# Encoder layer with gated depthwise convolution, neighbourhood attention and squared-ReLU MLP

A Trainium2 kernel in Tile, and a series of changes to it. Each change is traced through the code, then its result is given.

The kernel walks one list of steps: projection groups from `SEQ`, output groups from `OUT`, then the MLP chunks. Weights stream through `WR` and are split into high and low float32r parts in `WH` and `WL` (or, where `res` is given, in `UH`/`UL` or `Ah`/`Al`), and each product with them is the sum of three matmuls that leaves out low times low. Attention heads and some normalisations and activation splits are functions hung on step numbers: `bg_pe` functions are emitted before a step's matmuls and `bg` functions after them, while convolution taps and the convolution's layer norm are drained from `queue` by a cost model. Under `tc.manual_schedule()` the emission order of this loop is the program order, and Tile derives the semaphores from it. `M`, `S`, `U`, `G` and the `X` tiles are reused from phase to phase, so correctness rests on each writer being emitted before its reader and after the previous reader.

## The reference

~~~python
import jax, jax.numpy as jnp
from jax import lax
import numpy as np
D_MODEL = 2048
BATCH = 1
SEQ = 512
DEPTH = 1
GRID_W = 64
MIX_WIDTH = D_MODEL
CONV_WIDTH = MIX_WIDTH // 2
NA_HEADS = 16
NA_HEAD_DIM = (MIX_WIDTH - CONV_WIDTH) // NA_HEADS
NA_WIDTH = NA_HEADS * NA_HEAD_DIM
CONV_KERNEL = 31
WIN_ROWS_MAX = 8
WIN_COLS = 16
D_FF = 4 * D_MODEL
IN_COLS = 2 * CONV_WIDTH + 3 * NA_WIDTH
RMS_EPS = 1e-6
LN_EPS = 1e-5
NEG_INF = -1e30
kernel_name = "hybrid_conv_natten_encoder"
def rms_norm(x, g):
    xf = x.astype(jnp.float32)
    y = xf * lax.rsqrt(jnp.mean(xf * xf, axis=-1, keepdims=True) + RMS_EPS)
    return (y * g.astype(jnp.float32)).astype(x.dtype)
def layer_norm(x, g, b):
    xf = x.astype(jnp.float32)
    mu = jnp.mean(xf, axis=-1, keepdims=True)
    xc = xf - mu
    var = jnp.mean(xc * xc, axis=-1, keepdims=True)
    y = xc * lax.rsqrt(var + LN_EPS) * g.astype(jnp.float32) + b.astype(jnp.float32)
    return y.astype(x.dtype)
def conformer_conv_group(a, gate, w_dw, b_dw, ln_g, ln_b):
    u = a * jax.nn.sigmoid(gate)
    u = lax.conv_general_dilated(
        u, w_dw[:, None, :].astype(u.dtype),
        window_strides=(1,),
        padding=[(CONV_KERNEL // 2, CONV_KERNEL // 2)],
        dimension_numbers=("NWC", "WIO", "NWC"),
        feature_group_count=CONV_WIDTH,
    ) + b_dw.astype(u.dtype)
    return jax.nn.silu(layer_norm(u, ln_g, ln_b))
def neighbourhood_attention_group(q, k, v, rpb):
    B, T, _ = q.shape
    rows = T // GRID_W
    kr = min(WIN_ROWS_MAX, rows)
    r = np.arange(rows)
    c = np.arange(GRID_W)
    row_start = np.clip(r - kr // 2, 0, rows - kr)
    row_idx = row_start[:, None] + np.arange(kr)[None, :]
    col_start = np.clip(c - WIN_COLS // 2, 0, GRID_W - WIN_COLS)
    col_mask = (c[None, :] >= col_start[:, None]) & (c[None, :] < col_start[:, None] + WIN_COLS)
    dr = row_idx - r[:, None] + (WIN_ROWS_MAX - 1)
    dc = np.clip(c[None, :] - c[:, None], -(WIN_COLS - 1), WIN_COLS - 1) + (WIN_COLS - 1)
    bias = rpb[:, dr[:, None, :, None], dc[None, :, None, :]].astype(jnp.float32)
    def to_grid(t):
        return t.reshape(B, rows, GRID_W, NA_HEADS, NA_HEAD_DIM)
    qg, kg, vg = to_grid(q), to_grid(k), to_grid(v)
    k_rows = kg[:, row_idx]
    v_rows = vg[:, row_idx]
    s = jnp.einsum("brwhd,brkvhd->bhrwkv", qg, k_rows,
                   preferred_element_type=jnp.float32) * (NA_HEAD_DIM ** -0.5)
    s = jnp.where(col_mask[:, None, :], s + bias, NEG_INF)
    p = jax.nn.softmax(s.reshape(B, NA_HEADS, rows, GRID_W, kr * GRID_W), axis=-1)
    p = p.reshape(s.shape).astype(v.dtype)
    o = jnp.einsum("bhrwkv,brkvhd->brwhd", p, v_rows)
    return o.reshape(B, T, NA_WIDTH)
def setup_inputs(seed: int = 0) -> dict:
    key = jax.random.key(seed)
    ks = jax.random.split(key, 16)
    f32 = jnp.float32
    x = jax.random.normal(ks[0], (BATCH, SEQ, D_MODEL), f32)
    w_in = jax.random.normal(ks[1], (DEPTH, D_MODEL, IN_COLS), f32) * D_MODEL ** -0.5
    w_dw = jax.random.normal(ks[2], (DEPTH, CONV_KERNEL, CONV_WIDTH), f32) * CONV_KERNEL ** -0.5
    b_dw = jax.random.normal(ks[3], (DEPTH, CONV_WIDTH), f32) * 0.01
    conv_ln_g = 1.0 + 0.05 * jax.random.normal(ks[4], (DEPTH, CONV_WIDTH), f32)
    conv_ln_b = 0.01 * jax.random.normal(ks[5], (DEPTH, CONV_WIDTH), f32)
    rpb = 0.02 * jax.random.normal(ks[6], (DEPTH, NA_HEADS, 2 * WIN_ROWS_MAX - 1, 2 * WIN_COLS - 1), f32)
    w_out = jax.random.normal(ks[7], (DEPTH, MIX_WIDTH, D_MODEL), f32) * MIX_WIDTH ** -0.5
    w_up = jax.random.normal(ks[8], (DEPTH, D_MODEL, D_FF), f32) * D_MODEL ** -0.5
    w_down = jax.random.normal(ks[9], (DEPTH, D_FF, D_MODEL), f32) * D_FF ** -0.5
    pre_mix_g = 1.0 + 0.05 * jax.random.normal(ks[10], (DEPTH, D_MODEL), f32)
    post_mix_g = 1.0 + 0.05 * jax.random.normal(ks[11], (DEPTH, D_MODEL), f32)
    pre_mlp_g = 1.0 + 0.05 * jax.random.normal(ks[12], (DEPTH, D_MODEL), f32)
    post_mlp_g = 1.0 + 0.05 * jax.random.normal(ks[13], (DEPTH, D_MODEL), f32)
    return {"x": x, "w_in": w_in, "w_dw": w_dw, "b_dw": b_dw, "conv_ln_g": conv_ln_g,
            "conv_ln_b": conv_ln_b, "rpb": rpb, "w_out": w_out, "w_up": w_up, "w_down": w_down,
            "pre_mix_g": pre_mix_g, "post_mix_g": post_mix_g, "pre_mlp_g": pre_mlp_g,
            "post_mlp_g": post_mlp_g}
def reference(x, w_in, w_dw, b_dw, conv_ln_g, conv_ln_b, rpb, w_out, w_up, w_down,
              pre_mix_g, post_mix_g, pre_mlp_g, post_mlp_g):
    splits = [CONV_WIDTH, 2 * CONV_WIDTH, 2 * CONV_WIDTH + NA_WIDTH, 2 * CONV_WIDTH + 2 * NA_WIDTH]
    for l in range(DEPTH):
        h = rms_norm(x, pre_mix_g[l])
        proj = h @ w_in[l]
        a, gate, q, k, v = jnp.split(proj, splits, axis=-1)
        yc = conformer_conv_group(a, gate, w_dw[l], b_dw[l], conv_ln_g[l], conv_ln_b[l])
        ya = neighbourhood_attention_group(q, k, v, rpb[l])
        mix = jnp.concatenate([yc, ya], axis=-1) @ w_out[l]
        x = x + rms_norm(mix, post_mix_g[l])
        h = rms_norm(x, pre_mlp_g[l])
        f = jnp.square(jax.nn.relu(h @ w_up[l])) @ w_down[l]
        x = x + rms_norm(f, post_mlp_g[l])
    return x
_drawn_inputs = setup_inputs
def setup_inputs(seed=0):
    import zlib
    import numpy as np
    out = dict(_drawn_inputs(seed))
    spreads = {}
    factors = {'b_dw': 4.321, 'conv_ln_b': 7.182, 'rpb': 8.0}
    for name, (base, spread) in spreads.items():
        noise = np.random.default_rng([zlib.crc32(name.encode()), seed]).standard_normal(out[name].shape)
        drawn = base * np.exp(spread * noise) if base else spread * noise
        out[name] = __import__('jax').numpy.asarray(drawn.astype(out[name].dtype))
    for name, factor in factors.items():
        out[name] = (out[name] * factor).astype(out[name].dtype)
    return out
~~~

## The kernel

This version passes the check below.

~~~python
from contextlib import ExitStack
import numpy as np
import concourse.bass as bass
import concourse.tile as tile
from concourse import mybir
from concourse._compat import with_exitstack
from concourse.masks import make_identity
F32 = mybir.dt.float32
F32R = mybir.dt.float32r
AF = mybir.ActivationFunctionType
ALU = mybir.AluOpType
AX = mybir.AxisListType
P = 128
T = 512
D = 2048
KT = D // P
F = 4 * D
CW = 1024
HEADS = 16
HD = 64
GW = 64
ROWS = T // GW
CK = 31
TAPPAD = CK // 2
WC = 16
RMS_EPS = 1e-6
LN_EPS = 1e-5
NEG = -1e30
NCH = 8
FC = F // NCH
TAP = 0.78
TR = 5
PV = 3
OFF = 0.5
PERIOD = (7.0, 6.0, 8.0, 8.0)
LNC = 0.66
SLACK = 0.6
MARG = 2.5
START = (0, 1, 3, 4)
PBASE = (384, 0, 1024, 704)
PW = 1344
PK = 16 + 16 + 8 + 8 + 8 + 8 * CK
SEQ = (("ag", 0), ("ag", 1), ("qk", 0), ("v", 0), ("ag", 2), ("qk", 1), ("v", 1), ("ag", 3),
       ("qk", 2), ("v", 2), ("qk", 3), ("v", 3))
YA, YC = tuple(range(8)), tuple(range(8, 16))
OUT = ((0, YA[:4] + YC, "part"), (1, YA[:6] + YC, "part"), (2, YA[:6] + YC + YA[6:], "full"),
       (0, YA[4:], "rest"), (1, YA[6:], "rest"), (3, YA, "open"), (3, YC, "seq"))
@with_exitstack
def encoder_layer(ctx, tc, xT, xp, wst, pk, gmix, gmlp, rawb, maskc, out):
    nc = tc.nc
    sb = ctx.enter_context(tc.tile_pool(name="sb", bufs=1))
    psp = ctx.enter_context(tc.tile_pool(name="ps", bufs=1, space=bass.MemoryType.PSUM))
    ctx.enter_context(tc.manual_schedule())
    Ah = sb.tile([P, KT, T], F32R, name="Ah")
    Al = sb.tile([P, KT, T], F32R, name="Al")
    M = sb.tile([P, 16, T], F32, name="M")
    S = sb.tile([P, 12, T], F32R, name="S")
    U = sb.tile([P, 2560], F32R, name="U")
    X = [sb.tile([P, D], F32, name=f"X{j}") for j in range(4)]
    G = sb.tile([P, D], F32, name="G")
    WR = [sb.tile([P, 1024], F32, name=f"WR{i}") for i in range(3)]
    WH = [sb.tile([P, 512], F32R, name=f"WH{i}") for i in range(4)]
    WL = [sb.tile([P, 512], F32R, name=f"WL{i}") for i in range(4)]
    PRM = sb.tile([P, PK], F32, name="PRM")
    ident = sb.tile([P, P], F32, name="ident")
    ones = sb.tile([P, 1], F32, name="ones")
    rb = sb.tile([P, T], F32, name="rb")
    junk = sb.tile([P, T], F32, name="junk")
    sm = sb.tile([P, 64], F32, name="sm")
    B = [psp.tile([P, 512], F32, name=f"B{i}") for i in range(8)]
    g1c = PRM[:, 0:16]
    g2c = PRM[:, 16:32]
    bdw = PRM[:, 32:40]
    lng = PRM[:, 40:48]
    lnb = PRM[:, 48:56]
    wdw = PRM[:, 56:56 + 8 * CK].rearrange("p (j d) -> p j d", d=CK)
    pp = X[0][:, 0:PW]
    vraw = X[1][:, 0:1024]
    comb = X[2][:, 0:768]
    mask = X[2][:, 768:1536]
    RAW = [X[2][:, 1536:1920], X[3][:, 0:384]]
    tmp = [X[0][:, 1344:1888], X[1][:, 1344:1888], X[3][:, 384:928], X[3][:, 928:1472]]
    up = [X[3][:, 1472:2016], G[:, 0:544], G[:, 544:1088], G[:, 1088:1632]]
    tl = [t[:, 0:T] for t in tmp]
    UH = [S[:, i, :] for i in range(8)]
    UL = [S[:, 8 + i, :] for i in range(4)] + [U[:, 512 * i:512 * i + 512] for i in range(4)]
    QH = [S[:, 0, :], S[:, 1, :]]
    QL = [S[:, 2, :], S[:, 3, :]]
    KH = [S[:, 4, :], S[:, 5, :]]
    KL = [S[:, 6, :], S[:, 7, :]]
    VH = [S[:, 8 + j // 2, 256 * (j % 2):256 * (j % 2) + 256] for j in range(4)]
    VL = [S[:, 10 + j // 2, 256 * (j % 2):256 * (j % 2) + 256] for j in range(4)]
    PTH = U[:, 0:1280]
    PTL = U[:, 1280:2560]
    f = lambda ap: ap.bitcast(F32)
    act = nc.scalar.activation
    V = nc.vector
    mm = nc.tensor.matmul
    clk = {"pe": 0.0, "dve": 0.0}
    def dv(c):
        clk["dve"] += c
    def copy(o, i, scale=1.0):
        act(o, i, AF.Copy, scale=scale)
    pieces = []
    ring = [0]
    blk = 0
    steps = []
    def add_pieces(n, per, width, gain=None, res=None):
        nonlocal blk
        first = len(pieces)
        for i in range(n):
            a = b = ring[0]
            if res is None:
                if width == 512:
                    a = (a + 1) // 2 * 2
                ring[0] = b = a + width // 256
            pieces.append(dict(blk=blk + i // per, off=(i % per) * width, w=width, a=a, b=b,
                               g=None if gain is None else g2c[:, i:i + 1],
                               res=None if res is None else (res[0][i], res[1][i])))
        blk += n // per
        return first
    loaded = [0]
    prepped = [0]
    def load_block(b):
        t = WR[b % 3]
        if b:
            nc.sync.dma_start(t, wst[b])
    def ensure_loaded(b):
        while loaded[0] <= min(b, nblk - 1):
            load_block(loaded[0])
            loaded[0] += 1
    def ahead(p):
        t = p
        while t + 1 < len(pieces) and pieces[t + 1]["res"] is None and pieces[t + 1]["b"] - pieces[p]["a"] <= 8:
            t += 1
        return t
    def ensure(p):
        while prepped[0] <= min(p, len(pieces) - 1):
            q = pieces[prepped[0]]
            ensure_loaded(q["blk"])
            raw = WR[q["blk"] % 3][:, q["off"]:q["off"] + q["w"]]
            if q["res"] is None:
                i, o = q["a"] // 2 % 4, q["a"] % 2 * 256
                h, l = WH[i][:, o:o + q["w"]], WL[i][:, o:o + q["w"]]
            else:
                h, l = q["res"]
            q["h"], q["l"] = h, l
            if q["g"] is None:
                copy(h, raw)
                V.tensor_tensor(l, raw, f(h), ALU.subtract)
            else:
                copy(h, raw, q["g"])
                V.scalar_tensor_tensor(l, raw, q["g"], f(h), ALU.mult, ALU.subtract)
            dv(0.6 * q["w"] / 512)
            prepped[0] += 1
            if prepped[0] == len(pieces) or pieces[prepped[0]]["blk"] != q["blk"]:
                ensure_loaded(q["blk"] + 3)
    for kind, gi in SEQ:
        fp = add_pieces(16, 4 if kind == "v" else 2, 256 if kind == "v" else 512)
        for k in range(16):
            steps.append(dict(kind=kind, gi=gi, k=k, p=fp + k, n=16, cost=1.3 if kind == "v" else 2.6))
    for gi, (nb, ks, mode) in enumerate(OUT):
        fp = add_pieces(len(ks), 2, 512, res=(UH, UL) if mode == "seq" else None)
        if mode == "seq":
            for j in range(4):
                steps.append(dict(kind="oseq", j=j, p=fp, n=4, k=j, cost=5.2))
        else:
            for i, kk in enumerate(ks):
                steps.append(dict(kind="out", nb=nb, mode=mode, gi=gi, kk=kk, k=i, p=fp + i, n=len(ks), cost=2.6))
    for c in range(NCH):
        for g in range(2):
            fp = add_pieces(16, 2, 512, gain=True)
            k0 = 0
            if c == 0 and g == 0:
                steps.append(dict(kind="up0", c=c, g=g, k=3, p=fp, n=16, cost=10.4))
                k0 = 4
            for k in range(k0, 16):
                steps.append(dict(kind="up", c=c, g=g, k=k, p=fp + k, n=16, cost=2.6))
        for nb in range(4):
            last = c == NCH - 1 and nb == 3
            fp = add_pieces(8, 2, 512, res=([Ah[:, i, :] for i in range(8)], [Al[:, i, :] for i in range(8)]) if last else None)
            if last:
                for j in range(4):
                    steps.append(dict(kind="dseq", c=c, nb=nb, j=j, k=j, p=fp, n=4, cost=5.2))
            else:
                for k in range(8):
                    steps.append(dict(kind="down", c=c, nb=nb, k=k, p=fp + k, n=8, cost=2.6))
    nblk = blk
    assert tuple(wst.shape) == (nblk, P, 1024)
    vt = []
    t = 0.0
    for s in steps:
        vt.append(t)
        t += s["cost"] / 2.6
    vt.append(t)
    def at(v):
        i = 0
        while vt[i] < v - 1e-6:
            i += 1
        return i
    def first(kind, **kw):
        for i, s in enumerate(steps):
            if s["kind"] == kind and all(s[a] == b for a, b in kw.items()):
                return i
        raise KeyError(kind)
    bg_pe, bg = {}, {}
    def on_pe(v, fn):
        bg_pe.setdefault(at(v), []).append(fn)
    def on(v, fn):
        bg.setdefault(at(v), []).append(fn)
    def rstd(ss, n, scale, eps, col):
        v = sm[:, col + 4:col + 4 + n]
        s_ = sm[:, col + 8:col + 8 + n]
        r = sm[:, col:col + n]
        V.tensor_scalar(v, ss, scale, eps, ALU.mult, ALU.add)
        act(s_, v, AF.Sqrt)
        V.reciprocal(r, s_)
        V.tensor_tensor(s_, r, r, ALU.mult)
        V.tensor_tensor(s_, s_, v, ALU.mult)
        V.tensor_scalar(s_, s_, -0.5, 1.5, ALU.mult, ALU.add)
        V.tensor_tensor(r, r, s_, ALU.mult)
        dv(0.5)
        return r
    def bcast(r4, bank):
        for j in range(4):
            mm(B[bank][:, P * j:P * j + P], r4[:, j:j + 1].to_broadcast([P, P]), ident, start=True, stop=True)
    def colsum(src, bank):
        for j in range(4):
            mm(B[bank][:, j:j + 1], src[:, P * j:P * j + P], ones, start=True, stop=True)
    xt_loaded = [0]
    def load_xT(b):
        if b:
            nc.scalar.dma_start(M[:, 2 * b:2 * b + 2, :], xT[b].rearrange("p (k t) -> p k t", k=2))
    a_done = [0]
    def a_prep(k):
        while a_done[0] <= min(k, KT - 1):
            i = a_done[0]
            copy(Ah[:, i, :], M[:, i, :], g1c[:, i:i + 1])
            V.scalar_tensor_tensor(Al[:, i, :], M[:, i, :], g1c[:, i:i + 1], f(Ah[:, i, :]), ALU.mult, ALU.subtract)
            dv(0.66)
            a_done[0] += 1
    nc.vector.memset(ones, 1.0)
    nc.vector.memset(f(WH[3]), 0.0)
    nc.gpsimd.dma_start(PRM[:, 0:32], pk[:, 0:32])
    nc.sync.dma_start(M[:, 0, :], xT[0][:, 0:512])
    nc.scalar.dma_start(WR[0][:, 0:512], wst[0][:, 0:512])
    nc.sync.dma_start(M[:, 1, :], xT[0][:, 512:1024])
    nc.sync.dma_start(WR[0][:, 512:1024], wst[0][:, 512:1024])
    copy(sm[:, 63:64], ones)
    for i in range(7):
        mm(B[7], WH[3][:, 0:P], WH[3], start=True, stop=True)
    load_xT(1)
    nc.scalar.dma_start(PRM[:, 32:], pk[:, 32:])
    for b in range(2, 8):
        on(b - 2, lambda b=b: load_xT(b))
    make_identity(nc, ident)
    def x_stat(k):
        a = tl[3]
        if k == 0:
            act(a, M[:, 0, :], AF.Square)
        else:
            act(tl[k % 3], M[:, k, :], AF.Square)
            nc.gpsimd.tensor_tensor(a, a, tl[k % 3], ALU.add)
    r1 = sm[:, 16:20]
    for k in range(16):
        on(max(0, k - 3), lambda k=k: x_stat(k))
    on_pe(14, lambda: colsum(tl[3], 7))
    def r1_b():
        bcast(r1, 4)
        act(rb, B[4], AF.Copy)
    on(14, lambda: rstd(B[7][:, 0:4], 4, 1.0 / D, RMS_EPS, 16))
    on_pe(15, r1_b)
    def attn_setup():
        nc.gpsimd.memset(pp, 0.0)
        for u in up:
            nc.gpsimd.memset(u, 0.0)
        nc.gpsimd.dma_start(mask, maskc)
    on(13, attn_setup)
    queue = []
    def grc(ap):
        return ap.rearrange("p (g r c) -> p g r c", g=8, r=8)
    def nat(ap):
        return ap.rearrange("p (r g c) -> p g r c", r=8, g=8)
    def evac_ag(gi):
        for i in range(4):
            V.tensor_tensor(tl[i], B[i], rb, ALU.mult)
            dv(0.6)
        for i in range(2):
            act(tl[2 + i], tl[2 + i], AF.Sigmoid)
        us = [up[2 * (gi % 2) + i] for i in range(2)]
        for i in range(2):
            nc.gpsimd.tensor_tensor(nat(us[i][:, TAPPAD:TAPPAD + T]), grc(tl[i]), grc(tl[2 + i]), ALU.mult)
        for d in range(CK):
            for i in range(2):
                j = 2 * gi + i
                src = us[i][:, d:d + T]
                if d == 0:
                    queue.append((0.35, lambda j=j, src=src: V.tensor_scalar(
                        M[:, j, :], src, wdw[:, j, 0:1], bdw[:, j:j + 1], ALU.mult, ALU.add)))
                else:
                    queue.append((TAP, lambda j=j, src=src, d=d: V.scalar_tensor_tensor(
                        M[:, j, :], src, wdw[:, j, d:d + 1], M[:, j, :], ALU.mult, ALU.add)))
        acc = M[:, 14, :]
        for i in range(2):
            j = 2 * gi + i
            a = M[:, 0, :] if j == 1 else acc
            if j:
                queue.append((0.0, lambda a=a, j=j: nc.gpsimd.tensor_tensor(acc, a, M[:, j, :], ALU.add)))
        if gi == 3:
            layer_norm()
    def layer_norm():
        acc, sq = M[:, 14, :], M[:, 15, :]
        mub = up[0][:, 0:T]
        rot = [up[1][:, 0:T], up[2][:, 0:T], up[3][:, 0:T]]
        mean = sm[:, 32:36]
        q = queue.append
        def sqr(j):
            if j == 0:
                act(sq, M[:, 0, :], AF.Square)
            else:
                t = rot[j % 3]
                act(t, M[:, j, :], AF.Square)
                nc.gpsimd.tensor_tensor(sq, sq, t, ALU.add)
        def center(j):
            V.tensor_tensor(M[:, j, :], M[:, j, :], mub, ALU.subtract)
            sqr(j)
        def fin(j):
            t = rot[j % 3]
            V.tensor_tensor(t, M[:, j, :], mub, ALU.mult)
            act(grc(M[:, j, :]), nat(t), AF.Silu, bias=lnb[:, j:j + 1], scale=lng[:, j:j + 1])
        q(("gap", 2))
        q((0.1, lambda: (colsum(acc, 7), V.tensor_scalar(mean, B[7][:, 0:4], 1.0 / CW, None, ALU.mult))))
        q(("gap", 1))
        q((0.0, lambda: (bcast(mean, 7), copy(mub, B[7]))))
        q(("gap", 1))
        for j in range(8):
            q((LNC, lambda j=j: center(j)))
        q(("gap", 4))
        q((0.5, lambda: (colsum(sq, 7), rstd(B[7][:, 0:4], 4, 1.0 / CW, LN_EPS, 36))))
        q(("gap", 1))
        q((0.0, lambda: (bcast(sm[:, 36:40], 7), copy(mub, B[7]))))
        q(("gap", 1))
        for j in range(8):
            q((LNC, lambda j=j: fin(j)))
    def evac_qk(gi):
        for i in range(4):
            V.tensor_tensor(tl[i], B[i], rb, ALU.mult)
            dv(0.6)
        if gi < 3:
            split_qk()
    def split_qk():
        hs = QH + KH
        ls = QL + KL
        for i in range(4):
            copy(hs[i], tl[i])
            V.tensor_tensor(ls[i], tl[i], f(hs[i]), ALU.subtract)
            dv(0.66)
    def split_v():
        for j in range(4):
            src = vraw[:, 256 * j:256 * j + 256]
            copy(VH[j], src)
            V.tensor_tensor(VL[j], src, f(VH[j]), ALU.subtract)
            dv(0.35)
    def evac_v(gi):
        if gi == 3:
            for j in range(4):
                copy(vraw[:, 256 * j:256 * j + 256], B[j][:, 0:256], r1[:, j:j + 1])
            return
        for j in range(4):
            copy(VH[j], B[j][:, 0:256], r1[:, j:j + 1])
            V.scalar_tensor_tensor(VL[j], B[j][:, 0:256], r1[:, j:j + 1], f(VH[j]), ALU.mult, ALU.subtract)
            dv(0.4)
    def load_raw(h):
        nc.gpsimd.dma_start(RAW[h % 2], rawb[h])
    def make_comb(h):
        r = RAW[h % 2]
        win = bass.AP(tensor=r.tensor, offset=r.offset, ap=[list(r.ap[0]), [64, 3], [1, 256]])
        nc.gpsimd.tensor_tensor(comb.rearrange("p (a b) -> p a b", a=3), win,
                                mask.rearrange("p (a b) -> p a b", a=3), ALU.add)
    def windows(pp):
        return bass.AP(tensor=pp.tensor, offset=pp.offset + 64, ap=[list(pp.ap[0]), [320, 4], [1, 256]])
    def att_scores(h):
        hl = h % 4
        pr, o = hl // 2, 64 * (hl % 2)
        for half in range(2):
            bank = B[4 + half]
            for sl, b in enumerate(((1, 0), (3, 2))[half]):
                dst = bank[:, 256 * sl:256 * sl + 256]
                tq = slice(P * b, P * b + P)
                ks = slice(64 * START[b], 64 * START[b] + 256)
                qh, ql = QH[pr][o:o + 64, tq], QL[pr][o:o + 64, tq]
                kh, kl = KH[pr][o:o + 64, ks], KL[pr][o:o + 64, ks]
                mm(dst, qh, kh, start=True, stop=False, skip_group_check=True)
                mm(dst, qh, kl, start=False, stop=False, skip_group_check=True)
                mm(dst, ql, kh, start=False, stop=True, skip_group_check=True)
        clk["pe"] += 1.3
    def att_soft1(h):
        w = windows(pp)
        for half in range(2):
            V.scalar_tensor_tensor(w[:, 2 * half:2 * half + 2, :], B[4 + half].rearrange("p (a b) -> p a b", a=2),
                                   HD ** -0.5, comb[:, 256 * (1 - half):256 * (1 - half) + 512].rearrange("p (a b) -> p a b", a=2),
                                   ALU.mult, ALU.add)
        V.tensor_reduce(sm[:, 48:52], w, AX.X, ALU.max, negate=True)
        dv(2.5)
    def att_exp(h):
        w = windows(pp)
        for i in range(4):
            act(w[:, i, :], w[:, i, :], AF.Exp, bias=sm[:, 48 + i:49 + i], accum_out=sm[:, 52 + i:53 + i])
    def att_norm(h):
        w = windows(pp)
        V.reciprocal(sm[:, 56:60], sm[:, 52:56])
        dv(0.1)
        for i in range(4):
            copy(w[:, i, :], w[:, i, :], sm[:, 56 + i:57 + i])
    TRB = (((0, 6), 0), ((0, 6), 0))
    def att_transpose(h):
        for bank, cols in ((6, (384, 0, 1088 + 128, 704 + 128)), (4, (512, 128, 960)), (5, (256, 1088, 704))):
            for i, c in enumerate(cols):
                nc.tensor.transpose(B[bank][:, P * i:P * i + P], pp[:, c:c + P], ident)
        clk["pe"] += 1.0
    def att_pt(h):
        for bank, o, n in ((6, 0, 512), (4, 512, 384), (5, 896, 384)):
            copy(PTH[:, o:o + n], B[bank][:, 0:n])
            V.tensor_tensor(PTL[:, o:o + n], B[bank][:, 0:n], f(PTH[:, o:o + n]), ALU.subtract)
        dv(1.6)
    def att_pv(h):
        pr = (h % 4) // 2
        vs = slice(P * pr, P * pr + P)
        lst = ((0, 0, 0, 256), (3, 256, 256, 256), (1, 512, 0, 384), (2, 896, 128, 384))
        first_ = True
        for kt, o, q0, n in lst:
            for a, b in ((VH, PTH), (VH, PTL), (VL, PTH)):
                mm(B[7][:, q0:q0 + n], a[kt][:, vs], b[:, o:o + n], start=first_,
                   stop=(kt == 2 and a is VL), skip_group_check=True)
                first_ = False
        clk["pe"] += 1.6
    def att_out(h):
        o = 64 * (h % 2)
        act(M[o:o + 64, 8 + h // 2, :], B[7][o:o + 64, :], AF.Copy)
    def plan_attention():
        starts = {}
        e = [vt[first("v", gi=g, k=15)] + 0.5 for g in range(4)]
        period = PERIOD
        for h in range(HEADS):
            g = h // 4
            starts[h] = e[g] + OFF + period[g] * (h % 4)
            if h:
                starts[h] = max(starts[h], starts[h - 1] + TR + 1)
        on(starts[11] + 0.5, split_qk)
        on(starts[11] + TR + PV + 0.5, split_v)
        late = vt[first("out", gi=0, k=0)]
        assert starts[9] + TR + PV < late + 13 and starts[11] + TR + PV < late + 14
        assert starts[13] + TR + PV < late + 36 and starts[15] + TR + PV < late + 37
        for h in range(HEADS):
            v = starts[h]
            on(v - 4, lambda h=h: load_raw(h))
            on(max(v - 1, starts[h - 1] + 1 if h else 0), lambda h=h: make_comb(h))
            on_pe(v, lambda h=h: att_scores(h))
            on(v + 1, lambda h=h: att_soft1(h))
            on(v + 2, lambda h=h: att_exp(h))
            on(v + 3, lambda h=h: att_norm(h))
            tr = TR
            on_pe(v + tr, lambda h=h: att_transpose(h))
            on(v + tr, lambda h=h: att_pt(h))
            on_pe(v + tr + PV, lambda h=h: att_pv(h))
            on(v + tr + PV, lambda h=h: att_out(h))
    plan_attention()
    def mix_prep(kk):
        src = M[:, (kk + 8) % 16, :]
        copy(Ah[:, kk, :], src)
        V.tensor_tensor(Al[:, kk, :], src, f(Ah[:, kk, :]), ALU.subtract)
        dv(0.6)
    def flush():
        while queue:
            it = queue.pop(0)
            if it[0] != "gap":
                dv(it[0])
                it[1]()
    s0 = first("out", gi=0, k=0)
    for k in range(4):
        bg.setdefault(s0 + k - 7, []).append(lambda k=k: mix_prep(k))
    for k in range(8):
        bg.setdefault(s0 + 1 + k, []).append(lambda k=k: (flush(), mix_prep(8 + k)))
    for k in (4, 5):
        bg.setdefault(s0 + 9 + k, []).append(lambda k=k: mix_prep(k))
    for k in (6, 7):
        bg.setdefault(s0 + 30 + k, []).append(lambda k=k: mix_prep(k))
    def load_gains(src):
        nc.gpsimd.dma_start(G, bass.AP(tensor=src.tensor, offset=src.offset, ap=[[0, P], [1, D]]))
    def load_x():
        for j in range(4):
            nc.gpsimd.dma_start(X[j], xp[P * j:P * j + P])
    bg.setdefault(s0 + 14, []).append(lambda: load_gains(gmix))
    bg.setdefault(s0 + 38, []).append(load_x)
    ss = sm[:, 0:16]
    def evac_out(nb, mode, bank):
        gb = G[:, 512 * nb:512 * nb + 512]
        for j in range(4):
            m = M[:, 4 * nb + j, :]
            b = bank[j]
            if mode == "part":
                copy(m, b)
                continue
            if mode == "rest":
                V.tensor_tensor(m, b, m, ALU.add)
                b = m
            act(junk, b, AF.Square, accum_out=ss[:, 4 * j + nb:4 * j + nb + 1])
            if mode == "full":
                V.tensor_tensor(m, b, gb, ALU.mult)
            dv(0.6)
        if mode == "rest":
            for j in range(4):
                m = M[:, 4 * nb + j, :]
                nc.gpsimd.tensor_tensor(m, m, gb, ALU.mult)
    def tot_rstd(j, col):
        V.tensor_reduce(sm[:, 60 + j:61 + j], ss[:, 4 * j:4 * j + 4], AX.X, ALU.add)
        return rstd(sm[:, 60 + j:61 + j], 1, 1.0 / D, RMS_EPS, col)
    def oseq_post(j):
        act(junk, B[j], AF.Square, accum_out=ss[:, 4 * j + 3:4 * j + 4])
        V.tensor_tensor(M[:, 12 + j, :], B[j], G[:, 1536:2048], ALU.mult)
        if j in (1, 2):
            z_split(j - 1, (0, 1))
        r = tot_rstd(j, 20 if j % 2 else 32)
        add_scaled(j, r, (2, 3))
        for nb in (0, 1):
            xs = X[j][:, 512 * nb:512 * nb + 512]
            V.scalar_tensor_tensor(xs, M[:, 4 * nb + j, :], r, xs, ALU.mult, ALU.add)
        if j:
            z_split(j - 1, (2, 3) if j < 3 else range(4))
    def add_scaled(j, r, nbs):
        for nb in nbs:
            xs = X[j][:, 512 * nb:512 * nb + 512]
            copy(M[:, 4 * nb + j, :], M[:, 4 * nb + j, :], r)
            nc.gpsimd.tensor_tensor(xs, xs, M[:, 4 * nb + j, :], ALU.add)
    def z_transpose(j):
        for qd in range(4):
            for i in range(4):
                k = 4 * qd + i
                nc.tensor.transpose(B[4 + qd][:, P * i:P * i + P], X[j][:, P * k:P * k + P], ident)
        clk["pe"] += 1.6
    def z_split(j, qds):
        tk = slice(P * j, P * j + P)
        for qd in qds:
            src = B[4 + qd].rearrange("p (a b) -> p a b", a=4)
            hd = Ah[:, 4 * qd:4 * qd + 4, tk]
            copy(hd, src)
            V.tensor_tensor(Al[:, 4 * qd:4 * qd + 4, tk], src, f(hd), ALU.subtract)
    def x1_stat(j):
        act(M[:, j:16:4, :], X[j].rearrange("p (a b) -> p a b", a=4), AF.Square, accum_out=sm[:, j:j + 1])
    r2 = sm[:, 16:20]
    def r2_b():
        bcast(r2, 4)
        act(rb, B[4], AF.Copy)
    def evac_up(c, g):
        set_ = 4 * ((2 * c + g) % 2)
        for i in range(4):
            b = B[set_ + i]
            V.scalar_tensor_tensor(b, b, 0.0, rb, ALU.max, ALU.mult)
            act(b, b, AF.Square)
            copy(UH[4 * g + i], b)
            dv(0.6)
        for i in range(4):
            b = B[set_ + i]
            V.tensor_tensor(UL[4 * g + i], b, f(UH[4 * g + i]), ALU.subtract)
            dv(0.6)
    def evac_down(c, nb, set_):
        for j in range(4):
            m = M[:, 4 * nb + j, :]
            if c == 0:
                copy(m, B[set_ + j])
            else:
                V.tensor_tensor(m, B[set_ + j], m, ALU.add)
                dv(0.6)
            if c == NCH - 1:
                act(junk, m, AF.Square, accum_out=ss[:, 4 * j + nb:4 * j + nb + 1])
        if c == NCH - 1:
            for j in range(4):
                m = M[:, 4 * nb + j, :]
                nc.gpsimd.tensor_tensor(m, m, G[:, 512 * nb:512 * nb + 512], ALU.mult)
    def dseq_post(j, set_):
        m = M[:, 12 + j, :]
        V.tensor_tensor(m, B[set_ + j], m, ALU.add)
        act(junk, m, AF.Square, accum_out=ss[:, 4 * j + 3:4 * j + 4])
        mg = B[set_ + j] if j == 3 else m
        (V if j == 3 else nc.gpsimd).tensor_tensor(mg, m, G[:, 1536:2048], ALU.mult)
        r = tot_rstd(j, 20 if j % 2 else 32)
        off = 1 if j == 3 else 2
        add_scaled(j, r, range(off))
        for nb in range(off, 4):
            xs = X[j][:, 512 * nb:512 * nb + 512]
            V.scalar_tensor_tensor(xs, mg if nb == 3 else M[:, 4 * nb + j, :], r, xs, ALU.mult, ALU.add)
            if j == 3:
                nc.sync.dma_start(out[P * j:P * j + P, 512 * nb:512 * nb + 512], xs)
        if j == 3:
            nc.scalar.dma_start(out[P * j:P * j + P, 0:512], X[j][:, 0:512])
        else:
            nc.sync.dma_start(out[P * j:P * j + P], X[j])
    su = first("up0")
    bg.setdefault(su + 1, []).append(lambda: load_gains(gmlp))
    for j in range(4):
        bg.setdefault(su + 2 + j, []).append(lambda j=j: x1_stat(j))
    bg.setdefault(su + 7, []).append(lambda: rstd(sm[:, 0:4], 4, 1.0 / D, RMS_EPS, 16))
    bg_pe.setdefault(su + 9, []).append(r2_b)
    gap_until = 0.0
    set_ = 0
    for si, s in enumerate(steps):
        kind, p, k = s["kind"], s["p"], s["k"]
        lastk = k == s["n"] - 1
        if si == 0:
            for i in range(3):
                a_prep(i)
                ensure(i)
        elif kind == "ag" and s["gi"] == 0:
            a_prep(k + 2)
        if kind == "oseq" or kind == "dseq":
            ensure(p + 7 + (s["j"] + 1 if kind == "oseq" else 0))
        elif kind == "up0":
            ensure(p + 3)
        else:
            ensure(ahead(p))
            if (kind == "out" and s["mode"] == "open") or (kind == "down" and s["c"] == NCH - 1 and s["nb"] == 2):
                ensure(p + 3 + max(0, k - 4) * 2)
        start_pe = max(clk["pe"], 0)
        clk["dve"] = max(clk["dve"], start_pe - 0.6)
        for fn in bg_pe.get(si, ()):
            fn()
        q = pieces[p]
        if k == 0 and kind == "down":
            set_ = 4 - set_
        if kind == "up" or kind == "up0":
            set_ = 4 * ((2 * s["c"] + s["g"]) % 2)
        acc = B[set_:set_ + 4] if kind in ("up", "up0", "down", "dseq") else B[0:4]
        if kind == "out" and (s["nb"], s["mode"]) == (1, "rest"):
            acc = B[4:8]
        if kind in ("ag", "qk", "up"):
            order = [(n, t) for t in range(3) for n in range(4)] if si == 0 else [(n, t) for n in range(4) for t in range(3)]
            for n, t in order:
                w = q["l" if t == 2 else "h"][:, P * n:P * n + P]
                mm(acc[n], w, (Al if t == 1 else Ah)[:, k, :], start=(k == 0 and t == 0), stop=(lastk and t == 2),
                   skip_group_check=True)
        elif kind == "up0":
            for half in range(2):
                if half == 1:
                    z_transpose(3)
                    z_split(3, range(4))
                tk = slice(256 * half, 256 * half + 256)
                for kk in range(4):
                    qq = pieces[p + kk]
                    for n in range(4):
                        hh, ll = qq["h"][:, P * n:P * n + P], qq["l"][:, P * n:P * n + P]
                        mm(acc[n][:, tk], hh, Ah[:, kk, tk], start=(kk == 0 and half == 0), stop=False, skip_group_check=True)
                        mm(acc[n][:, tk], hh, Al[:, kk, tk], start=False, stop=False, skip_group_check=True)
                        mm(acc[n][:, tk], ll, Ah[:, kk, tk], start=False, stop=False, skip_group_check=True)
        elif kind == "v":
            for j in range(4):
                tk = slice(P * j, P * j + P)
                dst = acc[j][:, 0:256]
                mm(dst, Ah[:, k, tk], q["h"], start=(k == 0), stop=False)
                mm(dst, Al[:, k, tk], q["h"], start=False, stop=False)
                mm(dst, Ah[:, k, tk], q["l"], start=False, stop=lastk)
        elif kind in ("out", "down"):
            if kind == "out":
                ah, al = Ah[:, s["kk"], :], Al[:, s["kk"], :]
            else:
                ah, al = UH[k], UL[k]
            st, en = k == 0, lastk and s.get("mode") != "open"
            for j in range(4):
                tk = slice(P * j, P * j + P)
                mm(acc[j], ah[:, tk], q["h"], start=st, stop=False, skip_group_check=True)
                mm(acc[j], ah[:, tk], q["l"], start=False, stop=False, skip_group_check=True)
                mm(acc[j], al[:, tk], q["h"], start=False, stop=en, skip_group_check=True)
        elif kind in ("oseq", "dseq"):
            j = s["j"]
            if kind == "dseq" and j == 0:
                set_ = 4 - set_
                acc = B[set_:set_ + 4]
            tk = slice(P * j, P * j + P)
            for kk in range(8):
                qq = pieces[p + kk]
                if kind == "oseq":
                    ah, al = Ah[:, 8 + kk, tk], Al[:, 8 + kk, tk]
                else:
                    ah, al = UH[kk][:, tk], UL[kk][:, tk]
                mm(acc[j], ah, qq["h"], start=(kk == 0 and kind == "dseq"), stop=False, skip_group_check=True)
                mm(acc[j], al, qq["h"], start=False, stop=False, skip_group_check=True)
                mm(acc[j], ah, qq["l"], start=False, stop=(kk == 7), skip_group_check=True)
            if kind == "oseq":
                if j >= 1:
                    z_transpose(j - 1)
                oseq_post(j)
            else:
                dseq_post(j, set_)
        clk["pe"] += s["cost"]
        for fn in bg.get(si, ()):
            fn()
        while queue:
            it = queue[0]
            if it[0] == "gap":
                if gap_until == 0.0:
                    gap_until = si + it[1]
                if si < gap_until:
                    break
                gap_until = 0.0
                queue.pop(0)
                continue
            if clk["dve"] + it[0] > clk["pe"] - (MARG if lastk else SLACK):
                break
            queue.pop(0)
            dv(it[0])
            it[1]()
        if lastk:
            if kind == "ag":
                evac_ag(s["gi"])
            elif kind == "qk":
                evac_qk(s["gi"])
            elif kind == "v":
                evac_v(s["gi"])
            elif kind == "out":
                if s["mode"] != "open":
                    evac_out(s["nb"], s["mode"], acc)
            elif kind == "up":
                evac_up(s["c"], s["g"])
            elif kind == "down":
                evac_down(s["c"], s["nb"], set_)
def _layout(inputs):
    f = {k: np.asarray(v) for k, v in inputs.items()}
    r, g, c = np.meshgrid(np.arange(8), np.arange(8), np.arange(8), indexing="ij")
    perm = (r * GW + g * 8 + c).transpose(1, 0, 2).reshape(-1)
    x = f["x"].reshape(T, D)
    xp = np.ascontiguousarray(x[perm])
    xT = np.ascontiguousarray(xp.T.reshape(8, 2, P, T).transpose(0, 2, 1, 3).reshape(8, P, 1024))
    def blocks(w, per):
        k, n = w.shape
        return w.reshape(k // (P * per), per, P, n).transpose(0, 2, 1, 3).reshape(-1, P, 1024)
    wi, wo, wu, wd = f["w_in"][0], f["w_out"][0], f["w_up"][0], f["w_down"][0]
    parts = []
    for kind, gi in SEQ:
        s = lambda o: wi[:, o + 256 * gi:o + 256 * gi + 256]
        if kind == "ag":
            parts.append(blocks(np.concatenate([s(0), s(1024)], 1), 2))
        elif kind == "qk":
            parts.append(blocks(np.concatenate([s(2048), s(3072)], 1), 2))
        else:
            parts.append(blocks(s(4096), 4))
    for nb, ks, _ in OUT:
        rows = np.concatenate([np.arange(P) + P * ((k + 8) % 16) for k in ks])
        parts.append(blocks(wo[rows, 512 * nb:512 * nb + 512], 2))
    for ch in range(NCH):
        for g_ in range(2):
            o = FC * ch + 512 * g_
            parts.append(blocks(wu[:, o:o + 512], 2))
        for nb in range(4):
            parts.append(blocks(wd[FC * ch:FC * ch + FC, 512 * nb:512 * nb + 512], 2))
    wst = np.concatenate(parts, 0)
    cols = lambda v: v.reshape(-1, P).T
    pk = np.concatenate([cols(f["pre_mix_g"][0]), cols(f["pre_mlp_g"][0]), cols(f["b_dw"][0]),
                         cols(f["conv_ln_g"][0]), cols(f["conv_ln_b"][0]),
                         f["w_dw"][0].reshape(CK, 8, P).transpose(2, 1, 0).reshape(P, 8 * CK)], 1)
    rp = np.pad(f["rpb"][0], ((0, 0), (0, 0), (16, 16)))
    g2, rq, c8 = [a.reshape(-1) for a in np.meshgrid(np.arange(2), np.arange(8), np.arange(8), indexing="ij")]
    cq = g2 * 8 + c8
    jg, rk, ck = np.meshgrid(np.arange(6), np.arange(8), np.arange(8), indexing="ij")
    ri = rk.reshape(-1)[None, :] - rq[:, None] + 7
    ci = (jg * 8 + ck).reshape(-1)[None, :] - cq[:, None] + 15
    rawb = np.ascontiguousarray(rp[:, ri, ci])
    kg, _, kc = [a.reshape(-1) for a in np.meshgrid(np.arange(4), np.arange(8), np.arange(8), indexing="ij")]
    mask = np.zeros((P, 3, 256), np.float32)
    for v, b in ((0, 3), (1, 1), (2, 0)):
        cc = 16 * b + cq
        cs = np.clip(cc - WC // 2, 0, GW - WC)
        ckey = 8 * START[b] + kg * 8 + kc
        ok = (ckey[None, :] >= cs[:, None]) & (ckey[None, :] < cs[:, None] + WC)
        mask[:, v, :] = np.where(ok, 0.0, NEG)
    return perm, [("xT", xT), ("xp", xp), ("wst", wst), ("pk", np.ascontiguousarray(pk)),
                  ("gmix", f["post_mix_g"][0]), ("gmlp", f["post_mlp_g"][0]), ("rawb", rawb),
                  ("mask", mask.reshape(P, 768))]
def kernel(**inputs):
    import concourse.bacc as bacc
    from concourse.bass_utils import run_bass_kernel_spmd
    perm, arrs = _layout(inputs)
    nc = bacc.Bacc("TRN2", target_bir_lowering=False, num_devices=1)
    arrays, args = {}, []
    for name, a in arrs:
        a = np.ascontiguousarray(a)
        arrays[f"in_{name}_dram"] = a
        args.append(nc.dram_tensor(f"in_{name}_dram", a.shape, mybir.dt.from_np(a.dtype), kind="ExternalInput").ap())
    args.append(nc.dram_tensor("out_0_dram", (T, D), F32, kind="ExternalOutput").ap())
    with tile.TileContext(nc) as tc:
        encoder_layer(tc, *args)
    r = run_bass_kernel_spmd(nc, [arrays], core_ids=[0])
    got = np.asarray(r.results[0]["out_0_dram"])
    y = np.empty_like(got)
    y[perm] = got
    return y.reshape(1, T, D)
~~~

## The check

Each version is built for the chip and then run in the instruction-level simulator with its race detector on. The run must end, and the outputs must be finite and agree with the reference within bounds. A version can fail by a data race (a PSUM bank conflict among them), a semaphore race, a deadlock, NaN or inf, wrong values, a read of memory that it has not written, or a refusal by the build. The simulator fills memory that was never written with NaN and refuses most reads of bytes that still belong to an earlier tile. Tile gives a tile its slot at its first write; tiles of one tag take their slots in the order in which the code first writes them, while other ready work may be reordered; a deadlock over slots is found when the kernel is built.

## Change 1, to the kernel above

~~~diff
--- before.py
+++ after.py
@@ -43,8 +43,8 @@
 SEQ = (("ag", 0), ("ag", 1), ("qk", 0), ("v", 0), ("ag", 2), ("qk", 1), ("v", 1), ("ag", 3),
        ("qk", 2), ("v", 2), ("qk", 3), ("v", 3))
 YA, YC = tuple(range(8)), tuple(range(8, 16))
-OUT = ((0, YA[:4] + YC, "part"), (1, YA[:6] + YC, "part"), (2, YA[:6] + YC + YA[6:], "full"),
-       (0, YA[4:], "rest"), (1, YA[6:], "rest"), (3, YA, "open"), (3, YC, "seq"))
+OUT = ((0, YA[:6] + YC, "part"), (1, YA[:6] + YC, "part"), (2, YA[:6] + YC + YA[6:], "full"),
+       (0, YA[6:], "rest"), (1, YA[6:], "rest"), (3, YA, "open"), (3, YC, "seq"))
 @with_exitstack
 def encoder_layer(ctx, tc, xT, xp, wst, pk, gmix, gmlp, rawb, maskc, out):
     nc = tc.nc
~~~

The change moves k-tiles 4 and 5 from the later "rest" group of output block 0 into its first "part" group, leaving every mix_prep step where it was. Two things are to be checked: whether mix_prep has written slots 4 and 5 of Ah and Al before the first "out" group reads them, and whether the block count and row order of wst in _layout still match the pieces.

`SEQ` has twelve groups of 16 steps, so `s0` is 192, and `for k in (4, 5):` still places `mix_prep(k)` at `s0 + 9 + k`, steps 205 and 206. A `bg` function is emitted behind its step's matmuls. The first output group now has 14 steps, 192 to 205, with `kk` running 0 to 5 and then 8 to 15. Its matmuls take `Ah[:, 4, :]` and `Al[:, 4, :]` at step 196 and slot 5 at step 197. Nine steps before their refill, both slots still hold what `a_prep` wrote: the input scaled by `g1c`.

`OUT` drives `add_pieces` and `_layout` alike. The groups have 14, 14, 16, 2, 2, 8 and 8 pieces, 64 in all or 32 blocks, the same total as with 12 and 4, and the rows follow `ks`. The weights therefore match.

Block 0 multiplies the right weight rows by projection inputs in place of heads 8 to 11. Its "rest" group covers only k-tiles 6 and 7, so columns 0 to 511 of the mix are wrong.

Verdict: it gives wrong values.

Result: the version gave wrong values.

~~~text
output 0 (1, 512, 2048): relative error 2.905e-01 (under 2e-2 is asked for); farthest at (0, 176, 418): 8.162631034851074 for 4.025875568389893
~~~

## Change 2, to the kernel above

~~~diff
--- before.py
+++ after.py
@@ -30,12 +30,12 @@
 FC = F // NCH
 TAP = 0.78
 TR = 5
-PV = 3
-OFF = 0.5
-PERIOD = (7.0, 6.0, 8.0, 8.0)
-LNC = 0.66
-SLACK = 0.6
-MARG = 2.5
+PV = 2
+OFF = 1.0
+PERIOD = (8.0, 8.0, 7.0, 7.0)
+LNC = 1.2
+SLACK = 0
+MARG = 1.9
 START = (0, 1, 3, 4)
 PBASE = (384, 0, 1024, 704)
 PW = 1344
@@ -43,8 +43,8 @@
 SEQ = (("ag", 0), ("ag", 1), ("qk", 0), ("v", 0), ("ag", 2), ("qk", 1), ("v", 1), ("ag", 3),
        ("qk", 2), ("v", 2), ("qk", 3), ("v", 3))
 YA, YC = tuple(range(8)), tuple(range(8, 16))
-OUT = ((0, YA[:4] + YC, "part"), (1, YA[:6] + YC, "part"), (2, YA[:6] + YC + YA[6:], "full"),
-       (0, YA[4:], "rest"), (1, YA[6:], "rest"), (3, YA, "open"), (3, YC, "seq"))
+OUT = ((0, YA[:6] + YC, "part"), (1, YA[:6] + YC, "part"), (2, YA[:6] + YC + YA[6:], "full"),
+       (0, YA[6:], "rest"), (1, YA[6:], "rest"), (3, YA, "open"), (3, YC, "seq"))
 @with_exitstack
 def encoder_layer(ctx, tc, xT, xp, wst, pk, gmix, gmlp, rawb, maskc, out):
     nc = tc.nc
@@ -444,13 +444,8 @@
         for h in range(HEADS):
             g = h // 4
             starts[h] = e[g] + OFF + period[g] * (h % 4)
-            if h:
-                starts[h] = max(starts[h], starts[h - 1] + TR + 1)
         on(starts[11] + 0.5, split_qk)
-        on(starts[11] + TR + PV + 0.5, split_v)
-        late = vt[first("out", gi=0, k=0)]
-        assert starts[9] + TR + PV < late + 13 and starts[11] + TR + PV < late + 14
-        assert starts[13] + TR + PV < late + 36 and starts[15] + TR + PV < late + 37
+        on(starts[11] + 7.5, split_v)
         for h in range(HEADS):
             v = starts[h]
             on(v - 4, lambda h=h: load_raw(h))
@@ -477,21 +472,19 @@
                 dv(it[0])
                 it[1]()
     s0 = first("out", gi=0, k=0)
-    for k in range(4):
+    for k in range(6):
         bg.setdefault(s0 + k - 7, []).append(lambda k=k: mix_prep(k))
     for k in range(8):
-        bg.setdefault(s0 + 1 + k, []).append(lambda k=k: (flush(), mix_prep(8 + k)))
-    for k in (4, 5):
-        bg.setdefault(s0 + 9 + k, []).append(lambda k=k: mix_prep(k))
-    for k in (6, 7):
-        bg.setdefault(s0 + 30 + k, []).append(lambda k=k: mix_prep(k))
+        bg.setdefault(s0 + 3 + k, []).append(lambda k=k: (flush(), mix_prep(8 + k)))
+    for k in range(6, 8):
+        bg.setdefault(s0 + 28 + k, []).append(lambda k=k: mix_prep(k))
     def load_gains(src):
         nc.gpsimd.dma_start(G, bass.AP(tensor=src.tensor, offset=src.offset, ap=[[0, P], [1, D]]))
     def load_x():
         for j in range(4):
             nc.gpsimd.dma_start(X[j], xp[P * j:P * j + P])
     bg.setdefault(s0 + 14, []).append(lambda: load_gains(gmix))
-    bg.setdefault(s0 + 38, []).append(load_x)
+    bg.setdefault(s0 + 36, []).append(load_x)
     ss = sm[:, 0:16]
     def evac_out(nb, mode, bank):
         gb = G[:, 512 * nb:512 * nb + 512]
~~~

The change sets new pacing constants, drops the minimum spacing between heads and the assertions, regroups OUT, and moves the mix_prep steps of k-tiles 4 to 15 and load_x. Two things are to be checked: whether att_out of heads 10 and 11 is emitted before mix_prep(5) reads their slot of M, and whether each head's att_transpose reads pp before the next head's att_soft1 overwrites it.

The v groups end at `e` = 56, 96, 136 and 160. With `OFF` 1.0 and period 7.0, heads 10, 11 and 12 start at 151, 158 and 161, and `att_out` follows seven units after a start: 158 for head 10, 165 for head 11. The last v group covers 152 to 159.5 in half units on steps 176 to 191, and step 192 is 160. The two writes are thus emitted at steps 188 and 197. `mix_prep(5)` sits at `s0 + k - 7`, step 190, and reads `M[:, 13, :]`, which these heads fill. Partitions 64 to 127 of it still hold the input tile from `load_xT`. No second `mix_prep(5)` is issued, so slot 5 of `Ah` and `Al` is wrong for all four output blocks.

Head 11's `att_transpose` is at 163, step 195. Head 12's `att_soft1` is at 162, step 194, and writes its scores into `pp` one step earlier. Head 11 thus transposes head 12's raw scores, a second fault. The stale read at step 190 is emitted first.

Verdict: it gives wrong values.

Result: the version gave wrong values.

~~~text
output 0 (1, 512, 2048): relative error 2.868e-01 (under 2e-2 is asked for); farthest at (0, 291, 1391): 0.6853950023651123 for 3.584472179412842
~~~

## Change 3, to the kernel above

~~~diff
--- before.py
+++ after.py
@@ -30,12 +30,12 @@
 FC = F // NCH
 TAP = 0.78
 TR = 5
-PV = 3
-OFF = 0.5
-PERIOD = (7.0, 6.0, 8.0, 8.0)
-LNC = 0.66
-SLACK = 0.6
-MARG = 2.5
+PV = 2
+OFF = 1.0
+PERIOD = (8.0, 8.0, 7.0, 7.0)
+LNC = 1.2
+SLACK = 0
+MARG = 1.9
 START = (0, 1, 3, 4)
 PBASE = (384, 0, 1024, 704)
 PW = 1344
@@ -491,7 +491,7 @@
         for j in range(4):
             nc.gpsimd.dma_start(X[j], xp[P * j:P * j + P])
     bg.setdefault(s0 + 14, []).append(lambda: load_gains(gmix))
-    bg.setdefault(s0 + 38, []).append(load_x)
+    bg.setdefault(s0 + 36, []).append(load_x)
     ss = sm[:, 0:16]
     def evac_out(nb, mode, bank):
         gb = G[:, 512 * nb:512 * nb + 512]
~~~

The change sets new values for PV, OFF, PERIOD, LNC, SLACK and MARG, and issues load_x two steps earlier. Two things are to be checked: whether load_x refills X only after the last heads have finished with pp, comb and RAW, and whether the new starts keep each head's reads of pp, PTH and PTL ahead of the next head's writes.

`load_x` is now at `s0 + 36`, step 228. Step 192 has time 160 and output steps last one unit. The last group would start at 161, 168, 175 and 182, and `starts[h - 1] + TR + 1` raises heads 12 to 14 to 164, 170 and 176, leaving head 15 at 182. Head 15 reads `RAW` in `make_comb` at 181, `comb` in `att_soft1` at 183 and `pp` in `att_transpose` at 187: steps 213, 215 and 219. `split_v` took `vraw` at step 198. All these reads of `X` precede step 228. The queue's layer norm also uses `up[0]` in `X[3]`, and `flush()` empties the queue at step 193.

Starts are at least 6 apart. For a head at v, transposes and `att_pt` fall at v + 5; the next scores into `B[4]` and `B[5]` come no sooner than v + 6 and the next write of `pp` than v + 7. `att_pv` reads `PTH` and `PTL` at v + 7, ahead of the next `att_pt` at v + 11 or later.

`att_out(11)` at step 197 precedes `mix_prep(5)` at 206, and `att_out(15)` at step 221 precedes `mix_prep(7)` at 229. The assertions compare 151, 165, 177 and 189 with 173, 174, 196 and 197.

Verdict: it passes the check.

Result: the version passed the check.

## Change 4, to the kernel above

~~~diff
--- before.py
+++ after.py
@@ -32,10 +32,10 @@
 TR = 5
 PV = 3
 OFF = 0.5
-PERIOD = (7.0, 6.0, 8.0, 8.0)
-LNC = 0.66
-SLACK = 0.6
-MARG = 2.5
+PERIOD = (7.0, 7.0, 6.0, 6.5)
+LNC = 0.9
+SLACK = 0.2
+MARG = 2.2
 START = (0, 1, 3, 4)
 PBASE = (384, 0, 1024, 704)
 PW = 1344
~~~

The change gives PERIOD, LNC, SLACK and MARG new values, which moves the starts of the heads and the pace of the queued vector work. Two things are to be checked: whether heads spaced by six still read pp, B[4] and B[5] before the next head overwrites them, and whether split_qk and split_v run after head 11's last reads and before head 12's first.

Heads 8 to 11 start at 136.5, 142.5, 148.5 and 154.5, heads 12 to 15 at 160.5, 167, 173.5 and 180; no gap is below 6. A head at v transposes `pp` and runs `att_pt` at v + 5. The next head writes `B[4]` and `B[5]` at v + 6 or later and `pp` at v + 7 or later, and one unit is at least one step there. For heads 11 and 12 this gives step 191 for the transposes and `att_pt`, 193 for the scores and 194 for `att_soft1`. `att_pv` reads `PTH` at v + 8, before the next `att_pt` at v + 11 or later.

Head 11's scores are emitted at step 181 and `split_qk` at 155, step 182, with `tl` filled at step 175. Head 12's scores follow at step 193. Head 11's `att_pv` and `split_v` both map to step 195, but `on_pe` work precedes the matmuls and `on` work follows them. Head 12's `att_pv` is at step 201.

The pacing constants keep the queue's order, and `flush()` empties it at step 193, before `att_out(12)` reuses `M[:, 14, :]` at step 201. The assertions compare 150.5, 162.5, 175 and 188 with 173, 174, 196 and 197, and hold.

Verdict: it passes the check.

Result: the version passed the check.

## Change 5, to the kernel above

This one passes the check and is taken as given; a later change starts from it.

~~~diff
--- before.py
+++ after.py
@@ -449,8 +449,7 @@
         on(starts[11] + 0.5, split_qk)
         on(starts[11] + TR + PV + 0.5, split_v)
         late = vt[first("out", gi=0, k=0)]
-        assert starts[9] + TR + PV < late + 13 and starts[11] + TR + PV < late + 14
-        assert starts[13] + TR + PV < late + 36 and starts[15] + TR + PV < late + 37
+        assert starts[13] + TR + PV < late + 34 and starts[15] + TR + PV < late + 35
         for h in range(HEADS):
             v = starts[h]
             on(v - 4, lambda h=h: load_raw(h))
~~~

## Change 6, to the kernel above

This one passes the check and is taken as given; a later change starts from it.

~~~diff
--- before.py
+++ after.py
@@ -227,7 +227,6 @@
     def colsum(src, bank):
         for j in range(4):
             mm(B[bank][:, j:j + 1], src[:, P * j:P * j + P], ones, start=True, stop=True)
-    xt_loaded = [0]
     def load_xT(b):
         if b:
             nc.scalar.dma_start(M[:, 2 * b:2 * b + 2, :], xT[b].rearrange("p (k t) -> p k t", k=2))
~~~

## Change 7, on top of change 5

~~~diff
--- before.py
+++ after.py
@@ -43,8 +43,8 @@
 SEQ = (("ag", 0), ("ag", 1), ("qk", 0), ("v", 0), ("ag", 2), ("qk", 1), ("v", 1), ("ag", 3),
        ("qk", 2), ("v", 2), ("qk", 3), ("v", 3))
 YA, YC = tuple(range(8)), tuple(range(8, 16))
-OUT = ((0, YA[:4] + YC, "part"), (1, YA[:6] + YC, "part"), (2, YA[:6] + YC + YA[6:], "full"),
-       (0, YA[4:], "rest"), (1, YA[6:], "rest"), (3, YA, "open"), (3, YC, "seq"))
+OUT = ((0, YA[:6] + YC, "part"), (1, YA[:6] + YC, "part"), (2, YA[:6] + YC + YA[6:], "full"),
+       (0, YA[6:], "rest"), (1, YA[6:], "rest"), (3, YA, "open"), (3, YC, "seq"))
 @with_exitstack
 def encoder_layer(ctx, tc, xT, xp, wst, pk, gmix, gmlp, rawb, maskc, out):
     nc = tc.nc
@@ -476,21 +476,19 @@
                 dv(it[0])
                 it[1]()
     s0 = first("out", gi=0, k=0)
-    for k in range(4):
+    for k in range(6):
         bg.setdefault(s0 + k - 7, []).append(lambda k=k: mix_prep(k))
     for k in range(8):
-        bg.setdefault(s0 + 1 + k, []).append(lambda k=k: (flush(), mix_prep(8 + k)))
-    for k in (4, 5):
-        bg.setdefault(s0 + 9 + k, []).append(lambda k=k: mix_prep(k))
-    for k in (6, 7):
-        bg.setdefault(s0 + 30 + k, []).append(lambda k=k: mix_prep(k))
+        bg.setdefault(s0 + 3 + k, []).append(lambda k=k: (flush(), mix_prep(8 + k)))
+    for k in range(6, 8):
+        bg.setdefault(s0 + 28 + k, []).append(lambda k=k: mix_prep(k))
     def load_gains(src):
         nc.gpsimd.dma_start(G, bass.AP(tensor=src.tensor, offset=src.offset, ap=[[0, P], [1, D]]))
     def load_x():
         for j in range(4):
             nc.gpsimd.dma_start(X[j], xp[P * j:P * j + P])
     bg.setdefault(s0 + 14, []).append(lambda: load_gains(gmix))
-    bg.setdefault(s0 + 38, []).append(load_x)
+    bg.setdefault(s0 + 36, []).append(load_x)
     ss = sm[:, 0:16]
     def evac_out(nb, mode, bank):
         gb = G[:, 512 * nb:512 * nb + 512]
~~~

The change moves k-tiles 4 and 5 of output block 0 into its first group, issues their mix_prep before the output steps begin, and shifts the mix_prep steps of k-tiles 6 to 15 and load_x. Two things are to be checked: whether load_x and mix_prep(7) follow the last head's final reads and att_out, and whether att_out of heads 10 and 11 has filled M before mix_prep(5) reads it.

`load_x` is at `s0 + 36`, step 228, and `mix_prep(7)` at `s0 + 28 + k`, step 227. Head 15 starts at 184.5. Its `att_soft1` reads `comb` at 185.5, step 218, its `att_transpose` reads `pp` at 189.5, step 222, and its `att_out` is at 192.5, step 225. Both followers come later, so this place holds.

`mix_prep(5)` now belongs to `for k in range(6):` and sits at `s0 + k - 7`, step 190. It copies `M[:, 13, :]` into slot 5 of `Ah` and `Al`. That slot of `M` is filled by `act(M[o:o + 64, 8 + h // 2, :], ...)` for h of 10 and 11. Head 10 starts at 152.5 and head 11 at 160.5; eight units later their `att_out` calls fall at 160.5 and 168.5, steps 193 and 201.

At step 190 neither half has been written, and all 128 partitions still hold the input tile that `load_xT(6)` brought in. `mix_prep(5)` is issued once, so every output block multiplies weight rows of heads 10 and 11 by raw input.

Verdict: it gives wrong values.

Result: the version gave wrong values.

~~~text
output 0 (1, 512, 2048): relative error 3.863e-01 (under 2e-2 is asked for); farthest at (0, 291, 1391): 0.2777096629142761 for 3.584472179412842
~~~

## Change 8, on top of change 6

~~~diff
--- before.py
+++ after.py
@@ -32,9 +32,9 @@
 TR = 5
 PV = 3
 OFF = 0.5
-PERIOD = (7.0, 6.0, 8.0, 8.0)
+PERIOD = (7.0, 7.0, 8.0, 6.0)
 LNC = 0.66
-SLACK = 0.6
+SLACK = 0
 MARG = 2.5
 START = (0, 1, 3, 4)
 PBASE = (384, 0, 1024, 704)
@@ -54,7 +54,7 @@
     Ah = sb.tile([P, KT, T], F32R, name="Ah")
     Al = sb.tile([P, KT, T], F32R, name="Al")
     M = sb.tile([P, 16, T], F32, name="M")
-    S = sb.tile([P, 12, T], F32R, name="S")
+    S = sb.tile([P, 14, T], F32R, name="S")
     U = sb.tile([P, 2560], F32R, name="U")
     X = [sb.tile([P, D], F32, name=f"X{j}") for j in range(4)]
     G = sb.tile([P, D], F32, name="G")
@@ -65,7 +65,7 @@
     ident = sb.tile([P, P], F32, name="ident")
     ones = sb.tile([P, 1], F32, name="ones")
     rb = sb.tile([P, T], F32, name="rb")
-    junk = sb.tile([P, T], F32, name="junk")
+    junk = S[:, 12, :]
     sm = sb.tile([P, 64], F32, name="sm")
     B = [psp.tile([P, 512], F32, name=f"B{i}") for i in range(8)]
     g1c = PRM[:, 0:16]
@@ -84,10 +84,9 @@
     tl = [t[:, 0:T] for t in tmp]
     UH = [S[:, i, :] for i in range(8)]
     UL = [S[:, 8 + i, :] for i in range(4)] + [U[:, 512 * i:512 * i + 512] for i in range(4)]
-    QH = [S[:, 0, :], S[:, 1, :]]
-    QL = [S[:, 2, :], S[:, 3, :]]
-    KH = [S[:, 4, :], S[:, 5, :]]
-    KL = [S[:, 6, :], S[:, 7, :]]
+    QS = [S[:, i, :] for i in range(4)]
+    KD = [S[:, i, :] for i in (6, 7, 12, 13)]
+    KL = [S[:, 4, :], S[:, 5, :]]
     VH = [S[:, 8 + j // 2, 256 * (j % 2):256 * (j % 2) + 256] for j in range(4)]
     VL = [S[:, 10 + j // 2, 256 * (j % 2):256 * (j % 2) + 256] for j in range(4)]
     PTH = U[:, 0:1280]
@@ -345,15 +344,20 @@
         for i in range(4):
             V.tensor_tensor(tl[i], B[i], rb, ALU.mult)
             dv(0.6)
-        if gi < 3:
+        if gi not in late_qk:
             split_qk()
     def split_qk():
-        hs = QH + KH
-        ls = QL + KL
-        for i in range(4):
-            copy(hs[i], tl[i])
-            V.tensor_tensor(ls[i], tl[i], f(hs[i]), ALU.subtract)
-            dv(0.66)
+        for pr in range(2):
+            q, k = tl[pr], tl[2 + pr]
+            for e in range(2):
+                o, x = slice(64 * e, 64 * e + 64), slice(64 - 64 * e, 128 - 64 * e)
+                qs, kd = QS[2 * pr + e], KD[2 * pr + e]
+                copy(qs[o], q[o])
+                V.tensor_tensor(qs[x], q[o], f(qs[o]), ALU.subtract)
+                copy(kd[o], k[o])
+                V.tensor_tensor(KL[pr][o], k[o], f(kd[o]), ALU.subtract)
+                nc.gpsimd.tensor_copy(kd[x], f(kd[o]))
+                dv(1.2)
     def split_v():
         for j in range(4):
             src = vraw[:, 256 * j:256 * j + 256]
@@ -361,7 +365,7 @@
             V.tensor_tensor(VL[j], src, f(VH[j]), ALU.subtract)
             dv(0.35)
     def evac_v(gi):
-        if gi == 3:
+        if gi in late_v:
             for j in range(4):
                 copy(vraw[:, 256 * j:256 * j + 256], B[j][:, 0:256], r1[:, j:j + 1])
             return
@@ -387,12 +391,9 @@
                 dst = bank[:, 256 * sl:256 * sl + 256]
                 tq = slice(P * b, P * b + P)
                 ks = slice(64 * START[b], 64 * START[b] + 256)
-                qh, ql = QH[pr][o:o + 64, tq], QL[pr][o:o + 64, tq]
-                kh, kl = KH[pr][o:o + 64, ks], KL[pr][o:o + 64, ks]
-                mm(dst, qh, kh, start=True, stop=False, skip_group_check=True)
-                mm(dst, qh, kl, start=False, stop=False, skip_group_check=True)
-                mm(dst, ql, kh, start=False, stop=True, skip_group_check=True)
-        clk["pe"] += 1.3
+                mm(dst, QS[hl][:, tq], KD[hl][:, ks], start=True, stop=False, skip_group_check=True)
+                mm(dst, QS[hl][o:o + 64, tq], KL[pr][o:o + 64, ks], start=False, stop=True, skip_group_check=True)
+        clk["pe"] += 0.9
     def att_soft1(h):
         w = windows(pp)
         for half in range(2):
@@ -436,20 +437,34 @@
     def att_out(h):
         o = 64 * (h % 2)
         act(M[o:o + 64, 8 + h // 2, :], B[7][o:o + 64, :], AF.Copy)
+    late_qk, late_v = set(), set()
+    s0 = first("out", gi=0, k=0)
     def plan_attention():
         starts = {}
-        e = [vt[first("v", gi=g, k=15)] + 0.5 for g in range(4)]
-        period = PERIOD
         for h in range(HEADS):
             g = h // 4
-            starts[h] = e[g] + OFF + period[g] * (h % 4)
-            if h:
-                starts[h] = max(starts[h], starts[h - 1] + TR + 1)
-        on(starts[11] + 0.5, split_qk)
-        on(starts[11] + TR + PV + 0.5, split_v)
+            if h % 4 == 0:
+                tq = vt[first("qk", gi=g, k=15)] + 0.9
+                tv = vt[first("v", gi=g, k=15)] + 0.5
+                if h:
+                    prev = starts[h - 1]
+                    if prev >= tq:
+                        late_qk.add(g)
+                        on(prev + 0.5, split_qk)
+                        tq = prev + 0.5
+                    if prev + TR + PV >= tv:
+                        late_v.add(g)
+                        on(prev + TR + PV + 0.5, split_v)
+                        tv = prev + TR + PV + 0.5 - TR
+                starts[h] = max(tq, tv) + OFF
+                if h:
+                    starts[h] = max(starts[h], prev + TR + 1)
+            else:
+                starts[h] = starts[h - 1] + PERIOD[g]
+        done = [starts[h] + TR + PV for h in range(HEADS)]
         late = vt[first("out", gi=0, k=0)]
-        assert starts[9] + TR + PV < late + 13 and starts[11] + TR + PV < late + 14
-        assert starts[13] + TR + PV < late + 36 and starts[15] + TR + PV < late + 37
+        assert done[7] < vt[s0 - 7 + 3] and done[9] < late + 13 and done[11] < late + 14
+        assert done[13] < late + 37 and done[15] < late + 38, (done, late)
         for h in range(HEADS):
             v = starts[h]
             on(v - 4, lambda h=h: load_raw(h))
@@ -458,11 +473,10 @@
             on(v + 1, lambda h=h: att_soft1(h))
             on(v + 2, lambda h=h: att_exp(h))
             on(v + 3, lambda h=h: att_norm(h))
-            tr = TR
-            on_pe(v + tr, lambda h=h: att_transpose(h))
-            on(v + tr, lambda h=h: att_pt(h))
-            on_pe(v + tr + PV, lambda h=h: att_pv(h))
-            on(v + tr + PV, lambda h=h: att_out(h))
+            on_pe(v + TR, lambda h=h: att_transpose(h))
+            on(v + TR, lambda h=h: att_pt(h))
+            on_pe(v + TR + PV, lambda h=h: att_pv(h))
+            on(v + TR + PV, lambda h=h: att_out(h))
     plan_attention()
     def mix_prep(kk):
         src = M[:, (kk + 8) % 16, :]
@@ -475,7 +489,6 @@
             if it[0] != "gap":
                 dv(it[0])
                 it[1]()
-    s0 = first("out", gi=0, k=0)
     for k in range(4):
         bg.setdefault(s0 + k - 7, []).append(lambda k=k: mix_prep(k))
     for k in range(8):
~~~

The change stacks high and low query halves in QS against duplicated keys in KD, cutting each score block to two matmuls, places junk in S, and replans the head starts. Two things are to be checked: whether split_qk fills both partition halves of QS and KD so that the matmuls sum all three products, and whether junk is written only after KD's last read of slot 12.

For each `pr` and `e`, `split_qk` writes the high query to `qs[o]` and its remainder to `qs[x]`, the other 64 partitions. It writes the high key to `kd[o]`, copies it to `kd[x]`, and puts the key remainder in `KL[pr][o]`. The four passes fill `QS[0]` to `QS[3]` and `KD[0]` to `KD[3]`, indexed by `hl`. The 128-row matmul sums high·high and low·high, and the 64-row one adds high·low: three products. For group 3, `split_qk` at 161 is emitted in step 193 behind head 11's scores, `split_v` at 169 in step 201 behind its `att_pv`, and head 12 starts at 166.5, step 199, with its `att_pv` at step 207.

Slot 12 is `KD[2]`, read last by head 14. It starts at 178.5, step 211. `junk` is first written by `evac_out` of the "full" group, at step 233; the "part" groups only copy. `UH`, `UL`, `VH` and `VL` stop at slot 11.

`S` grows by 4 KiB and the old `junk` frees 2 KiB, so the tiles take 205.97 KiB of the roughly 208 that the Trainium skill's SBUF page gives.

Verdict: it passes the check.

Result: the version passed the check.
